# Two-layer transformer trunk: FoX attention, sliding-window attention, convolutional feed-forward blocks

A Trainium2 kernel in raw Bass, and a series of changes to it. Each change is traced through the code, then its result is given.

The kernel streams weights in numbered units through a ring of `RAW` = 4 slots: the sync engine loads `raw`, ScalarE rounds it into `whi`, VectorE writes the remainder into `wlo`, and PE multiplies both against the activations. Each unit raises `w_land`, `hi_ready`, `lo_ready` and `unit_done` in turn, and the conversion of unit u + 4 waits for unit u to be done. Plans such as `fox_plan` and `swa_plan` are lists of steps that the compute engines walk in the same order, each doing its own part of a step, so attention work fills the gaps between weight units. The eight banks of `ps` are shared by projections, transposes, scores and outputs, and counting semaphores release them. The residual stream stays in `xk`, with norm gains, squares and transposes prepared at the borders between blocks.

## The inputs

The reference program's inputs, by name, type and shape:

~~~text
x: float32 [1, 256, 2048]
attn_norm: float32 [2, 2048]
ffn_norm: float32 [2, 2048]
fox_w_in: float32 [1, 2048, 6160]
fox_f_bias: float32 [1, 16]
fox_q_norm: float32 [1, 128]
fox_k_norm: float32 [1, 128]
fox_w_out: float32 [1, 2048, 2048]
swa_w_in: float32 [1, 2048, 2560]
swa_q_norm: float32 [1, 64]
swa_k_norm: float32 [1, 64]
swa_sinks: float32 [1, 32]
swa_w_out: float32 [1, 2048, 2048]
ffn_w_up: float32 [2, 2048, 11264]
ffn_conv_w: float32 [2, 3, 5632]
ffn_conv_b: float32 [2, 5632]
ffn_w_down: float32 [2, 5632, 2048]
~~~

## The kernel

This version passes the check below. Parts that the changes do not touch are left out, as marked.

~~~python
from contextlib import ExitStack
import numpy as np
import concourse.bass as bass
from concourse import mybir
F32 = mybir.dt.float32
F32R = mybir.dt.float32r
ACT = mybir.ActivationFunctionType
ALU = mybir.AluOpType
AX_X = mybir.AxisListType.X
P = 128
D = 2048
T = 256
TT = T // P
KT = D // P
FF = 11 * D // 4
FT = FF // P
LAYERS = 2
EPS = 1e-6
FOX_H, FOX_D = 16, 128
FOX_GROUPS = FOX_H // 4
SWA_H, SWA_KV, SWA_D = 32, 4, 64
SWA_GROUPS = SWA_H // 4
CHUNK = 64
NEG = -1e30
RAW = 4
UNIT = 1024
GROUP4 = 8
DOWN_UNITS = FT // 2
UP_GROUPS = FF // 512
OUT_UNITS = KT * D // UNIT
U_FOX = 0
F_AT = 8
U_FOX_OUT = U_FOX + 24 * FOX_GROUPS + 2
U_FFN = [U_FOX_OUT + OUT_UNITS, 0]
U_SWA = U_FFN[0] + 2 * GROUP4 * UP_GROUPS + 4 * DOWN_UNITS
SWA_CHUNKS = 5
U_SWA_OUT = U_SWA + 8 * SWA_CHUNKS
U_FFN[1] = U_SWA_OUT + OUT_UNITS
U_END = U_FFN[1] + 2 * GROUP4 * UP_GROUPS + 4 * DOWN_UNITS
def constant_table():
    i = np.arange(P)
    parts = {}
    parts["ident"] = np.eye(P)
# ... lines 44 to 50 left out
    parts["sin"] = tokens(np.sin(ang) * np.where(j < half, -1.0, 1.0)[None, :])
    at, cols = {}, 0
    for name, a in parts.items():
        at[name] = (cols, cols + a.shape[1])
        cols += a.shape[1]
    return np.concatenate([a.astype(np.float32) for a in parts.values()], axis=1), at
def trunk(nc, x, attn_norm, ffn_norm, fox_w_in, fox_f_bias, fox_q_norm, fox_k_norm, fox_w_out,
          swa_w_in, swa_q_norm, swa_k_norm, swa_sinks, swa_w_out, ffn_w_up, ffn_conv_w,
# ... lines 59 to 61 left out
    c_rows = nc.dram_tensor("c_rows", (FOX_H, T), F32, kind="Internal").ap()
    with ExitStack() as ctx:
        def sem(name):
            return ctx.enter_context(nc.semaphore(name))
        place = [nc.sbuf_base + (-nc.sbuf_base) % 512]
        def sb(name, shape, dt=F32, at=None):
            size = int(np.prod(shape[1:])) * 4
            size += -size % 32
            if at is None:
                at = place[0]
                place[0] += size
            assert at + size <= nc.sbuf_usable_end, (name, at + size)
            return nc.alloc_sbuf_tensor_at(name, shape, dt, offset=at)
# ... lines 75 to 100 left out
        def rg(name, shape, dt=F32):
            size = int(np.prod(shape[1:])) * 4
            size += -size % 32
            inr[0] += size
            assert inr[0] <= region + FT * 2 * T * 4
            return sb(name, shape, dt, at=inr[0] - size)
# ... lines 107 to 130 left out
        fb = rg("fb", [P, 1])
        qtok = sb("qtok", [P, TT, 4 * FOX_D], at=hf_at)
        kT = sb("kT", [P, 4, T], at=ybuf_at)
        inr[0] = own
        swa_tab = rg("swa_tab", [P, 2, TT, SWA_D])
        rot = rg("rot", [P, 4, TT, SWA_D])
        qw = rg("qw", [P, TT, 8, SWA_D])
        t1 = rg("t1", [P, TT, 8, SWA_D])
# ... lines 139 to 152 left out
        rls = rg("rls", [P, 4, 4])
        nsk = rg("nsk", [P, SWA_GROUPS, 2])
        gq = sb("gq", [P, SWA_D])
        gk = sb("gk", [P, SWA_D])
        sinks = sb("sinks", [P, SWA_H])
        small = sb("small", [FT, 4 * LAYERS, P], at=ybuf_at)
        grow = sb("grow", [KT, 2 * LAYERS, P], at=hf_at)
        ps = ctx.enter_context(nc.psum_tensor("ps", [P, 8, 512], F32))
        w_land = [sem(f"w_land{s}") for s in range(RAW)]
        x_land = [sem(f"x_land{q}") for q in range(4)]
        i_land = sem("i_land")
        c_land = sem("c_land")
        f_land = sem("f_land")
        s_land = sem("s_land")
        o_land = sem("o_land")
        hi_ready = sem("hi_ready")
        lo_ready = sem("lo_ready")
        unit_done = sem("unit_done")
        v_set = sem("v_set")
        p_tab = sem("p_tab")
        v_tab = sem("v_tab")
        g_land = sem("g_land")
        p_xt = sem("p_xt")
        v_x = sem("v_x")
        a_ss = sem("a_ss")
        v_ss = sem("v_ss")
        p_ss = sem("p_ss")
        a_rln = sem("a_rln")
        a_r = sem("a_r")
        a_rlc = sem("a_rlc")
        a_rc = sem("a_rc")
        a_hh = sem("a_hh")
        v_hl = sem("v_hl")
        a_fz = sem("a_fz")
        v_f = sem("v_f")
        a_f = sem("a_f")
        v_c = sem("v_c")
        f_sq = sem("f_sq")
        f_rd = sem("f_rd")
        f_ln = sem("f_ln")
        f_rk = sem("f_rk")
        f_qn = sem("f_qn")
        f_qt = sem("f_qt")
        f_qe = sem("f_qe")
        f_v = sem("f_v")
        b_land = sem("b_land")
        v_bm = sem("v_bm")
        v_gain = sem("v_gain")
        w_sq = sem("w_sq")
        w_rd = sem("w_rd")
        w_ln = sem("w_ln")
        w_rk = sem("w_rk")
        w_qn = sem("w_qn")
        w_t = sem("w_t")
        w_rope = sem("w_rope")
        w_qt = sem("w_qt")
        w_qe = sem("w_qe")
        v_gq = sem("v_gq")
        v_rot = sem("v_rot")
        g_zero = sem("g_zero")
        a_kz = sem("a_kz")
        a_vw = sem("a_vw")
        v_sink = sem("v_sink")
        s_s = sem("s_s")
        s_mx = sem("s_mx")
# ... lines 218 to 243 left out
        v_yr = sem("v_yr")
        v_tap = sem("v_tap")
        a_silu = sem("a_silu")
        a_u = sem("a_u")
        v_up = sem("v_up")
        v_gu = sem("v_gu")
        a_gh = sem("a_gh")
        v_glo = sem("v_glo")
        p_half = sem("p_half")
        v_out = sem("v_out")
        def rows(w, k0, kk, c0, cc):
            return w[k0 * P:(k0 + kk) * P, c0:c0 + cc].rearrange("(k p) c -> p k c", p=P)
        fox_in, swa_in = fox_w_in[0], swa_w_in[0]
        fox_cols = [0, D, 2 * D]
        F0 = 3 * D + FOX_H - P
        OUT_EARLY = 4
        SWA_OUT_EARLY = 12
        FOX_ORDER = [(g, j) for g in range(4) for j in range(8)]
        SWA_ORDER = [(g, j) for js in ((0, 1, 2, 3, 4), (5,), (6, 7)) for g in (0, 1) for j in js] + FOX_ORDER[16:]
        def fox_unit(i):
            return U_FOX + (i if i < F_AT else i + 2)
        def x_after(n, g):
            return 4 * (n - 1) + g + 1
        def fox_plan():
            steps = []
            for p in range(FOX_GROUPS + 1):
                h, a, m = 4 * p, 4 * (p - 1), 2 * p
                new = {7: [("sq", m), ("rd", m), ("ln", m), ("qn", m)],
                       9: [("qt", 2 * m), ("qe", 2 * m)],
                       10: [("qt", 2 * m + 1), ("qe", 2 * m + 1)],
                       15: [("sq", m + 1), ("rd", m + 1), ("ln", m + 1), ("qn", m + 1)],
                       16: [("bm", p)],
                       17: [("qt", 2 * m + 2), ("qe", 2 * m + 2)],
                       18: [("S", h), ("S", h + 1), ("qt", 2 * m + 3), ("qe", 2 * m + 3), ("mx", h), ("mx", h + 1)],
                       19: [("ex", h), ("ex", h + 1)],
                       20: [("S", h + 2), ("S", h + 3), ("pn", h), ("pn", h + 1), ("mx", h + 2), ("mx", h + 3)],
                       21: [("ex", h + 2), ("ex", h + 3)],
                       22: [("PT", h), ("pn", h + 2), ("pn", h + 3)],
                       23: [("PT", h + 1), ("evac_f", p)]}
                old = {0: [("PT", a + 2), ("PV", a), ("oh", a)], 1: [("PT", a + 3), ("PV", a + 1), ("oh", a + 1)],
                       2: [("PV", a + 2), ("oh", a + 2)], 3: [("PV", a + 3), ("oh", a + 3)]}
                first = {0: [("xt", 0, 1), ("prep", 0, 3), ("ss", 0, 2)], 1: [("xt", 0, 2), ("ss", 0, 3)], 3: [("xt", 0, 3)],
                         4: [("tab", 0), ("sum", 0)], 5: [("rcol", 0), ("stats", 0)],
                         7: [("unit", U_FOX + F_AT, "f", 0, 0), ("unit", U_FOX + F_AT + 1, "f", 0, 1)],
                         8: [("gain", 0)], 10: [("f1", 0)], 11: [("f2", 0)], 12: [("send", 0)], 14: [("spread", 0)]}
                for i in range(24 if p < FOX_GROUPS else OUT_EARLY):
                    if p < FOX_GROUPS:
                        steps.append(("unit", fox_unit(24 * p + i), "QKV"[i // 8], p, i % 8))
                        steps += new.get(i, [])
                    else:
                        steps.append(("unit", U_FOX_OUT + i, "o", 0, i))
                    if p == 0:
                        steps += first.get(i, [])
                    else:
                        steps += old.get(i, [])
            return steps
        def swa_plan():
            steps = []
            for slot in range(8 * SWA_CHUNKS + SWA_OUT_EARLY):
                before, after = [], []
                for c in range(1, SWA_CHUNKS):
                    for i in range(4):
                        u, at = 4 * (c - 1) + i, slot - (8 * c + 12 + (2 * i if c < SWA_CHUNKS - 1 else i))
                        before += {1: [("ex2", u), ("pn2", u)], 4: [("oh2", u)]}.get(at, [])
                        after += {0: [("S2", u)], 2: [("PT2", u)], 3: [("PV2", u)]}.get(at, [])
                chain = {0: [("xt", 2, 3), ("prep", 2, 3)], 1: [("rot", 0)], 2: [("sum", 2)], 4: [("rcol", 2)], 9: [("wv", 0)]}.get(slot, [])
                c, at = divmod(slot - 7, 8)
                if 0 <= c < SWA_CHUNKS:
                    chain += {0: [("wsq", c), ("wrd", c)], 1: [("wln", c), ("wqn", c)], 2: [("wr1", c)], 3: [("wr2", c)],
                              4: [("wqt", c), ("wqe", c)]}.get(at, [])
                steps += [s for kind in ("oh2", "ex2", "pn2") for s in before if s[0] == kind]
                if slot < 8 * SWA_CHUNKS:
                    steps.append(("unit", U_SWA + slot, "W", slot // 8, slot % 8))
                else:
                    n = slot - 8 * SWA_CHUNKS
                    steps.append(("unit", U_SWA_OUT + n, "o") + SWA_ORDER[n])
                steps += [s for kind in ("PV2", "PT2", "S2") for s in after if s[0] == kind]
                steps += chain
            return steps
        def border_steps(units, n, last):
            steps, waiting = [], None
            for u, kind, g, j in units:
                if j == last:
                    steps.append(("res", n, g, u))
                steps.append(("unit", u, kind, g, j))
                if n <= 3 and waiting is not None:
                    steps += [("xt", n, waiting), ("prep", n, waiting)]
                    waiting = None
                if n <= 3 and j == last:
                    steps.append(("ss", n, g))
                    waiting = g
            return steps
        def out_plan(base, first, n):
            order = FOX_ORDER if n == 1 else SWA_ORDER
            return border_steps([(base + i, "o") + order[i] for i in range(first, OUT_UNITS)], n, 7)
        def down_plan(layer):
            base = U_FFN[layer] + 16 * UP_GROUPS
            return border_steps([(base + i, "d", i // DOWN_UNITS, i % DOWN_UNITS) for i in range(4 * DOWN_UNITS)],
                                2 * layer + 2, DOWN_UNITS - 1)
        def head_bank(h):
            return 4 + h % 2
        def unit_bank(u):
            return 4 + u % 2
        def key_start(c):
            return (0, 0, CHUNK, 2 * CHUNK)[c]
        def stats_bank(n):
            return 5 if n == 0 else 7
        def stats_no(n):
            return (1, 2, 0, 3)[n]
        def group_bank(kind, g):
            if kind in "QKV":
                return 2 * ((3 * g + "QKV".index(kind)) % 2)
            if kind == "s":
                return (2, 0, 2, 6)[g]
            return 6 if kind == "o" and g == 3 else 2 * (g % 2)
        def swa_tile(c):
            return 4 if c == 0 else 8
        def xt_banks(n, g):
            return (4, 6, 2, 4)[g] if n == 0 else 4
        def proj_banks(u):
            return 6
        def q_chunks(m):
            return qc[:, m % 2, :, :, :]
        def out_half(u, h):
            c0 = 2 * CHUNK * (u % 2)
            return oT[:, 2 * (u // 2):2 * (u // 2) + 2, h, c0:c0 + 2 * CHUNK].rearrange("p f (c t) -> p f c t", c=2)
        def out_acc(u):
            return ps[:, 7, 0:2 * P].rearrange("p (c f t) -> p f c t", c=2, f=2)
        GAIN = (0, 2, 1, 3)
        block = ctx.enter_context(nc.Block())
        @block.sync
        def _(sp):
            def load(u, src, slot):
                n = src.shape[1]
                if not isinstance(u, int) or u >= RAW:
                    sp.wait_ge(lo_ready, u - RAW + 1)
                sp.dma_start(raw[slot][:, :].rearrange("p (k c) -> p k c", k=n), src)\
                    .then_inc(w_land[slot], 16)
            def fox_load(p, i):
                u = fox_unit(24 * p + i)
                load(u, rows(fox_in, 2 * (i % 8), 2, fox_cols[i // 8] + 512 * p, 512), u % RAW)
# ... lines 385 to 425 left out
            ffn_loads(0)
            sp.wait_ge(unit_done, U_SWA - 8)
            sp.dma_start(swa_tab[:, :, :, :].rearrange("p a t d -> p (a t d)"), consts[:, col["cos"][0]:col["sin"][1]]).then_inc(s_land, 16)
            for n in range(8 * SWA_CHUNKS):
# ... lines 430 to 444 left out
        def _(act):
# ... lines 446 to 454 left out
            def conv_hi(u, slot):
                act.wait_ge(w_land[slot], 16 * (u // RAW + 1))
                if u >= RAW:
                    act.wait_ge(unit_done, u - RAW + 1)
                act.activation(whi[slot][:, :], raw[slot][:, :], ACT.Copy).then_inc(hi_ready, 1)
            def conv_hi_loop(first, step, i, j):
                u0 = first + j
                act.wait_ge(w_land[u0 % RAW], (step // RAW * 16) * i + 16 * (u0 // RAW + 1))
                act.wait_ge(unit_done, step * i + (u0 - RAW + 1))
                act.activation(whi[u0 % RAW][:, :], raw[u0 % RAW][:, :], ACT.Copy).then_inc(hi_ready, 1)
            def square_x(n, g):
                c = slice(512 * g, 512 * g + 512)
# ... lines 467 to 476 left out
                last.then_inc(a_ss, 1)
            def prep(n, g):
                for q in range(4):
                    k = 4 * g + q
                    if q % 2 == 0:
                        act.wait_ge(p_xt, 8 * n + k // 2 + 1)
                    act.activation(hs[:, k, 0, :], ps[:, xt_banks(n, g) + q // 2, T * (q % 2):T * (q % 2) + T], ACT.Copy,
                                   scale=gains[:, GAIN[n], k:k + 1]).then_inc(a_hh, 1)
            def stats(n):
                b = stats_bank(n)
                act.wait_ge(p_ss, stats_no(n))
                act.activation(rln[:, :], ps[:, b, 0:T], ACT.Ln, bias=eps[:, 0:1], scale=1.0 / D).then_inc(a_rln, 1)
                act.wait_ge(a_rln, stats_no(n))
                act.activation(rbc[:, :], rln[:, :], ACT.Exp, scale=-0.5).then_inc(a_r, 1)
            def step(s):
# ... lines 492 to 501 left out
                elif kind == "rcol":
                    act.wait_ge(v_ss, n + 1)
                    act.activation(rlc[:, :], ssum[:, :], ACT.Ln, bias=eps[:, 0:1], scale=1.0 / D).then_inc(a_rlc, 1)
                    act.wait_ge(a_rlc, n // 2 + 1)
                    act.activation(rcol[:, :], rlc[:, :], ACT.Exp, scale=-0.5).then_inc(a_rc, 1)
                elif kind == "f1":
                    act.wait_ge(unit_done, U_FOX + F_AT + 2)
                    act.wait_ge(f_land, 4 * 16)
                    act.activation(fe[96:128, :], ps[0:32, 6, 0:T], ACT.Copy)
# ... lines 511 to 524 left out
                elif kind == "sq":
                    m = n
                    b = group_bank("QK"[m % 2], m // 2)
                    act.wait_ge(unit_done, fox_unit(24 * (m // 2) + 8 * (m % 2) + 7) + 1)
                    act.wait_ge(a_rc, 1)
                    act.wait_ge(a_ss, 4)
# ... lines 531 to 550 left out
                elif kind == "evac_f":
                    act.wait_ge(unit_done, fox_unit(24 * n + 23) + 1)
                    if n:
                        act.wait_ge(p_pv, 4 * n)
                    b = group_bank("V", n)
                    for t in range(TT):
                        last = act.activation(vt[:, t, :], ps[:, b + t, :], ACT.Copy, scale=rcol[:, t:t + 1])
                    last.then_inc(f_v, 1)
                elif kind == "wsq":
                    b, w = group_bank("W", n), SWA_D * swa_tile(n)
                    act.wait_ge(unit_done, U_SWA + 8 * n + 8)
                    act.wait_ge(a_rc, 2)
                    act.wait_ge(a_ss, 12)
                    if n:
                        act.wait_ge(w_rd, n)
                    for t in range(TT):
                        last = act.activation(sqj[:, t, 0:w], ps[:, b + t, 0:w], ACT.Square, scale=rcol[:, t:t + 1])
                    last.then_inc(w_sq, 1)
                elif kind == "wln":
                    h = TT * swa_tile(n)
                    act.wait_ge(w_rd, n + 1)
                    act.activation(lnw[:, 0:h], ssw[:, 0:h], ACT.Ln, bias=eps[:, 0:1], scale=1.0 / SWA_D).then_inc(w_ln, 1)
                    act.wait_ge(w_ln, n + 1)
                    if n:
                        act.wait_ge(w_qn, n)
                    act.activation(rw[:, :, 0:swa_tile(n)], lnw[:, 0:h].rearrange("p (t h) -> p t h", t=TT), ACT.Exp,
                                   scale=-0.5).then_inc(w_rk, 1)
                elif kind == "wqe":
                    act.wait_ge(w_qt, n + 1)
                    if n == 0:
                        act.wait_ge(g_zero, 2)
                        kzp = kz[:, :, :, :].rearrange("p (f h) a t -> p f h a t", h=2)
                        for half in range(2):
                            src = ps[SWA_D * half:SWA_D * half + SWA_D, 0, :].rearrange("p (f t) -> p f t", f=2)
                            act.activation(kzp[0:SWA_D, :, half, 0, :], src, ACT.Copy)
                            last = act.activation(kzp[SWA_D:P, :, half, 1, :], src, ACT.Copy)
                        last.then_inc(a_kz, 1)
                    else:
                        for g in (2 * n - 2, 2 * n - 1):
                            if g >= 2:
                                act.wait_ge(s_s, 2 * g - 2)
                            act.activation(q_chunks(g).rearrange("p c f t -> p f c t"),
                                           ps[:, group_bank("W", n) + g % 2, :].rearrange("p (f c t) -> p f c t", f=2, t=CHUNK),
                                           ACT.Copy).then_inc(w_qe, 1)
                elif kind == "wv":
                    act.wait_ge(unit_done, U_SWA + 8)
                    act.wait_ge(a_rc, 2)
                    act.wait_ge(g_zero, 2)
                    act.wait_ge(w_qn, 1)
                    for t in range(TT):
                        act.activation(vb[:, 2 * t, :, SWA_D:2 * SWA_D],
                                       ps[:, t, T:2 * T].rearrange("p (h d) -> p h d", d=SWA_D),
                                       ACT.Copy, scale=rcol[:, t:t + 1]).then_inc(a_vw, 1)
                    act.wait_ge(a_vw, 2)
                    act.activation(vb[0:CHUNK, 1, :, SWA_D:2 * SWA_D], vb[CHUNK:P, 0, :, SWA_D:2 * SWA_D], ACT.Copy)
                    act.activation(vb[CHUNK:P, 1, :, SWA_D:2 * SWA_D], vb[0:CHUNK, 2, :, SWA_D:2 * SWA_D],
                                   ACT.Copy).then_inc(a_v, 1)
                elif kind == "ex":
                    act.wait_ge(v_nm, n + 1)
                    if n >= 4:
                        act.wait_ge(p_pt, n - 3)
                    r = n % 4
                    act.activation(pr[:, r, 0:P], sc[:, n % 2, 0:P], ACT.Exp, bias=nm[:, r, 0:1], accum_out=ls[:, r, 0:1])
                    act.activation(pr[:, r, P:3 * P], sc[:, n % 2, P:3 * P], ACT.Exp, bias=nm[:, r, 1:2],
                                   accum_out=ls[:, r, 1:2]).then_inc(a_ex, 1)
                elif kind == "PT":
                    act.wait_ge(p_pt, n + 1)
# ... lines 618 to 620 left out
                elif kind == "oh":
                    act.wait_ge(p_pv, n + 1)
                    act.activation(oT[:, n, 0, :], ps[:, head_bank(n), 0:T], ACT.Copy).then_inc(a_oh, 1)
                elif kind == "ex2":
                    r, b = n % 4, unit_bank(n)
                    act.wait_ge(s_nm, n + 1)
# ... lines 627 to 634 left out
                    act.activation(ess[:, r, :], sds[:, r, :], ACT.Exp).then_inc(s_ex, 1)
                elif kind == "PT2":
                    act.wait_ge(s_pt, n + 1)
                    if n >= 2:
                        act.wait_ge(s_pv, n - 1)
                    act.activation(pTs[:, n % 2, :, :], ps[:, 6, :].rearrange("p (e r) -> p e r", e=4),
                                   ACT.Copy).then_inc(s_ptc, 1)
                elif kind == "oh2":
                    act.wait_ge(s_pv, n + 1)
                    act.activation(out_half(n, 0), out_acc(n), ACT.Copy).then_inc(s_oh, 1)
            def ffn(layer):
                base, it0 = U_FFN[layer], UP_GROUPS * layer
                def up_group(i, first):
                    for j in range(16):
                        conv_hi_loop(base + RAW, 16, i, j)
# ... lines 650 to 654 left out
                        if j == 7:
                            act.wait_ge(unit_done, 16 * i + (base + 8))
                            act.wait_ge(v_tap, 3 * i + (3 * it0 + 1))
                            act.activation(gbuf[:, :, 2:T + 2], ps[:, 0:4, 0:T], ACT.Copy).then_inc(a_g, 1)
# ... lines 659 to 661 left out
                        if j == 15:
                            act.wait_ge(unit_done, 16 * i + (base + 16))
                            act.wait_ge(v_glo, i + (it0 + 1))
                            act.activation(hf[:, :, :], ps[:, 4:8, 0:T], ACT.Copy).then_inc(a_u, 1)
# ... lines 666 to 673 left out
            act.wait_ge(v_tab, 1)
            prep(0, 0)
            conv_hi(0, 0)
            conv_hi(1, 1)
            square_x(0, 0)
            prep(0, 1)
            conv_hi(2, 2)
            conv_hi(3, 3)
            square_x(0, 1)
            prep(0, 2)
            for s in fox_plan() + out_plan(U_FOX_OUT, OUT_EARLY, 1):
                step(s)
# ... lines 686 to 690 left out
        def _(pool):
            pool.wait_ge(unit_done, U_SWA)
            pool.memset(vb[:, :, :, 0:SWA_D], 0.0)
            pool.memset(vb[:, :, :, 2 * SWA_D:3 * SWA_D], 0.0)
            pool.memset(prs[:, :, 0:2, CHUNK:P], 0.0)
            pool.memset(kz[0:SWA_D, :, 1, :], 0.0).then_inc(g_zero, 1)
            pool.wait_ge(g_zero, 1)
            pool.memset(kz[SWA_D:P, :, 0, :], 0.0).then_inc(g_zero, 1)
        @block.vector
        def _(dve):
            tt = dve.tensor_tensor
            def conv_lo(u):
                slot = u % RAW
                dve.wait_ge(hi_ready, u + 1)
                if U_FOX + F_AT <= u < U_FOX + F_AT + 2:
                    cols = lambda buf, c: buf[slot][:, :].rearrange("p (k c) -> p k c", c=P)[:, :, c:c + FOX_H]
                    tt(cols(whi, FOX_H), cols(raw, P - FOX_H), cols(whi, P - FOX_H).bitcast(F32), ALU.subtract).then_inc(lo_ready, 1)
                    return
                tt(wlo[slot][:, :], raw[slot][:, :], whi[slot][:, :].bitcast(F32), ALU.subtract).then_inc(lo_ready, 1)
            def conv_lo_loop(first, step_, i, j):
                u0 = first + j
                slot = u0 % RAW
                dve.wait_ge(hi_ready, step_ * i + (u0 + 1))
                tt(wlo[slot][:, :], raw[slot][:, :], whi[slot][:, :].bitcast(F32), ALU.subtract).then_inc(lo_ready, 1)
            def residual(n, g, u):
                b = group_bank(("o", "d", "s", "d")[n - 1], g)
                c = slice(512 * g, 512 * g + 512)
                if n == 4 and g == 3:
                    for t in range(TT):
                        dve.wait_ge(p_half if t == 0 else unit_done, 1 if t == 0 else u + 1)
                        tt(xk[:, t, c], xk[:, t, c], ps[:, b + t, :], ALU.add).then_inc(v_out, 1)
                else:
                    dve.wait_ge(unit_done, u + 1)
                    tt(xk[:, :, c], xk[:, :, c], ps[:, b:b + 2, :], ALU.add).then_inc(v_x, 1)
            def prep(n, g):
                for q in range(4):
                    k = 4 * g + q
                    if q % 2 == 0:
                        dve.wait_ge(a_hh, KT * n + k + 2)
                    dve.scalar_tensor_tensor(hs[:, k, 1, :], ps[:, xt_banks(n, g) + q // 2, T * (q % 2):T * (q % 2) + T],
                                             gains[:, GAIN[n], k:k + 1], hs[:, k, 0, :].bitcast(F32),
                                             ALU.mult, ALU.subtract).then_inc(v_hl, 1)
            def step(s):
                kind, n = s[0], s[1]
                if kind == "unit":
                    if n + RAW < U_END:
                        conv_lo(n + RAW)
                elif kind == "res":
                    residual(n, s[2], s[3])
                elif kind == "prep":
                    prep(n, s[2])
                elif kind == "tab":
                    dve.wait_ge(p_tab, 2)
                    dve.tensor_copy(conv[:, :, :, :], ps[:, 6, 0:8 * FT].rearrange("p (l w f) -> p l w f", l=LAYERS, w=4)).then_inc(v_tab, 1)
                elif kind == "sum":
                    dve.wait_ge(a_ss, 4 * n + 4)
                    dve.reduce_sum(ssum[:, :], ssp[:, :, :], AX_X).then_inc(v_ss, 1)
                elif kind == "f1":
                    r = slice(96, 128)
                    dve.wait_ge(a_fz, 1)
                    tt(fz[r, :], fz[r, :], ps[r, 6, T:2 * T], ALU.add).then_inc(v_f, 1)
                    dve.wait_ge(v_f, 1)
                    tt(fz[r, :], fz[r, :], fe[r, :], ALU.add).then_inc(v_f, 1)
                    dve.wait_ge(v_f, 2)
                    dve.wait_ge(a_r, 1)
                    dve.wait_ge(f_land, 4 * 16)
                    tt(fz[r, :], fz[r, :], rbc[r, :], ALU.mult).then_inc(v_f, 1)
                    dve.wait_ge(v_f, 3)
                    dve.tensor_scalar(fz[r, :], fz[r, :], fb[r, 0:1], None, ALU.add).then_inc(v_f, 1)
                    dve.wait_ge(v_f, 4)
                    dve.memset(fz[96:112, :], 0.0).then_inc(v_f, 1)
                    dve.wait_ge(v_f, 5)
# ... lines 763 to 766 left out
                    dve.tensor_scalar(fz[r, :], fz[r, :], 0.0, None, ALU.min).then_inc(v_f, 1)
                elif kind == "gain":
                    dve.wait_ge(f_land, 4 * 16)
                    dve.tensor_scalar(qg[:, :], qg0[:, :], FOX_D ** -0.5, None, ALU.mult).then_inc(v_gain, 1)
                elif kind == "f2":
                    r = slice(96, 128)
                    dve.wait_ge(v_f, 8)
# ... lines 774 to 776 left out
                    dve.tensor_tensor_scan(nc_k[r, :], ones_t[r, :], fz[r, :], 0.0, ALU.mult, ALU.add).then_inc(v_c, 1)
                elif kind == "rd":
                    dve.wait_ge(f_sq, n + 1)
                    if n:
                        dve.wait_ge(f_ln, n)
                    dve.reduce_sum(ssh[:, :], sqj[:, :, :].rearrange("p t (h d) -> p (t h) d", d=FOX_D), AX_X).then_inc(f_rd, 1)
                elif kind == "qn":
                    b = group_bank("QK"[n % 2], n // 2)
                    dve.wait_ge(f_rk, n + 1)
# ... lines 786 to 821 left out
                elif kind == "wqn":
# ... lines 823 to 827 left out
                    for t in range(TT):
                        last = dve.scalar_tensor_tensor(qw[:, t, 0:h, :], ps[:, b + t, 0:SWA_D * h].rearrange("p (h d) -> p h d", d=SWA_D),
                                                        rcol[:, t:t + 1], rw[:, t, 0:h, None].to_broadcast([P, h, SWA_D]),
                                                        ALU.mult, ALU.mult)
                    last.then_inc(w_qn, 1)
                elif kind == "wr1":
                    h, half, i = swa_tile(n), SWA_D // 2, 2 if n else 0
                    dve.wait_ge(w_qn, n + 1)
                    dve.wait_ge(v_rot, 2)
                    if n:
# ... lines 838 to 841 left out
                    tt(t2[:, :, 0:h, 0:half], qw[:, :, 0:h, half:], wide(rot[:, i + 1, :, 0:half], half), ALU.mult)
                    tt(t2[:, :, 0:h, half:], qw[:, :, 0:h, 0:half], wide(rot[:, i + 1, :, half:], half), ALU.mult).then_inc(w_t, 1)
                elif kind == "wr2":
                    h = swa_tile(n)
# ... lines 846 to 892 left out
            def ffn(layer):
                base, it0 = U_FFN[layer], UP_GROUPS * layer
                rms4 = rbc[:, None, :].to_broadcast([P, 4, T])
                def up_group(i, first):
                    for j in range(16):
                        conv_lo_loop(base + RAW, 16, i, j)
# ... lines 899 to 945 left out
            dve.wait_ge(p_tab, 1)
            dve.tensor_copy(gains[:, :, :], ps[:, 2, 0:4 * KT].rearrange("p (n k) -> p n k", k=KT)).then_inc(v_tab, 1)
            prep(0, 0)
            conv_lo(0)
# ... lines 950 to 961 left out
        def _(pe):
            def mm_hi(slot, kj, f, width, moving, bank, first, last=False):
                c = (kj * width + f) * P
                return pe.matmul(ps[:, bank, :], whi[slot][:, c:c + P], moving.rearrange("p h t -> p (h t)"),
                                 start=first, stop=last)
            def mm_lo(slot, kj, f, width, moving, bank, last):
                c = (kj * width + f) * P
                return pe.matmul(ps[:, bank, 0:T], wlo[slot][:, c:c + P], moving[:, 0, :], start=False, stop=last)
            def mm_x(slot, w, kj, src, h, t, bank, first, last):
                return pe.matmul(ps[:, bank + t, :], src[:, h, t * P:(t + 1) * P], w[slot][:, 512 * kj:512 * kj + 512],
                                 start=first, stop=last)
            def token_unit(s):
# ... lines 974 to 978 left out
                for k in (2 * j, 2 * j + 1):
# ... lines 980 to 985 left out
                    elif kind == "W" and g == 0:
                        pe.wait_ge(v_hl, 2 * KT + k + 1)
                    elif kind == "Q" and g == 0:
                        pe.wait_ge(v_hl, k + 1)
                    elif kind == "d" and g == 0:
                        pe.wait_ge(v_glo, UP_GROUPS * (0 if u < U_SWA else 1) + k // 4 + 2)
                if u == U_END - 1:
                    pe.wait_ge(lo_ready, u + 1)
                    for t in range(TT):
                        for kj in range(2):
# ... lines 996 to 998 left out
                            last = mm_x(slot, wlo, kj, src(k), 0, t, b, False, kj == 1)
                        last.then_inc(unit_done if t else p_half, 1)
                    return
                pe.wait_ge(hi_ready, u + 1)
# ... lines 1003 to 1008 left out
                for kj in range(2):
                    k = 2 * j + kj
                    for t in range(TT):
                        last = mm_x(slot, wlo, kj, src(k), 0, t, b, False, k == ends - 1)
                last.then_inc(unit_done, 1)
            def free_group(s):
                _, u, kind, g, j = s
# ... lines 1016 to 1028 left out
                if n == 3:
                    if g < 3:
                        pe.wait_ge(*((w_qe, 6), (w_qe, 8), (v_x, x_after(3, 0)))[g])
                    else:
                        pe.wait_ge(s_ptc, KT)
                        pe.wait_ge(s_ol, KT)
                    return
                if g >= 2:
# ... lines 1037 to 1047 left out
            def transposes(n, g):
                if n:
                    pe.wait_ge(v_x, x_after(n, g))
                    pe.wait_ge(v_hl, KT * n + 4 * g - (4 if g == 0 else 0))
                    if n == 2 and g == 0:
                        pe.wait_ge(v_up, UP_GROUPS + 1)
# ... lines 1054 to 1064 left out
            def unit(s):
# ... lines 1066 to 1073 left out
                for kj in range(8):
                    k = 8 * j + kj
                    pe.wait_ge(v_hl, k + 1)
                    last = mm_hi(slot, kj, 0, 1, hs[:, k, :, :], b, k == 0, k == KT - 1)
                last.then_inc(unit_done, 1)
            def step(s):
                kind, n = s[0], s[1]
# ... lines 1081 to 1175 left out
            def mean_square(n):
                b = stats_bank(n)
                pe.wait_ge(v_ss, n + 1)
                for t in range(TT):
                    last = pe.matmul(ps[:, b, t * P:(t + 1) * P], ssum[:, t:t + 1].to_broadcast([P, P]), ident[:, :],
                                     start=True, stop=True)
                last.then_inc(p_ss, 1)
            def ffn(layer):
                base, it0, n0 = U_FFN[layer], UP_GROUPS * layer, KT * (2 * layer + 1)
                pe.wait_ge(v_x, x_after(2 * layer + 1, 2))
                def up_group(i, first):
                    for j in range(16):
                        b = 4 * (j // 8)
# ... lines 1189 to 1205 left out
                        for kj, f in order:
                            k = 2 * (j % 8) + kj
                            last = mm_lo(slot, kj, f, 4, hs[:, k, :, :], b + f, k == KT - 1)
                        last.then_inc(unit_done, 1)
                        if first and j == 0:
                            transposes(2 * layer + 1, 3)
# ... lines 1212 to 1228 left out
_INS = ["x", "attn_norm", "ffn_norm", "fox_w_in", "fox_f_bias", "fox_q_norm", "fox_k_norm", "fox_w_out",
        "swa_w_in", "swa_q_norm", "swa_k_norm", "swa_sinks", "swa_w_out", "ffn_w_up", "ffn_conv_w",
        "ffn_conv_b", "ffn_w_down"]
def kernel(**inputs):
# ... lines 1233 to 1236 left out
    for name in _INS:
        a = np.ascontiguousarray(inputs[name])
        arrays[f"in_{name}"] = a
        args.append(nc.dram_tensor(f"in_{name}", a.shape, mybir.dt.from_np(a.dtype), kind="ExternalInput").ap())
    args.append(nc.dram_tensor("out_x", (1, T, D), F32, kind="ExternalOutput").ap())
# ... lines 1242 to 1245 left out
~~~

## The check

Each version is built for the chip and then run in the instruction-level simulator with its race detector on. The run must end, and the outputs must be finite and agree with the reference within bounds. A version can fail by a data race (a PSUM bank conflict among them), a semaphore race, a deadlock, NaN or inf, wrong values, a read of memory that it has not written, or a refusal by the build. The simulator fills memory that was never written with NaN and refuses most reads of bytes that still belong to an earlier tile.

## Change 1, to the kernel above

~~~diff
--- before.py
+++ after.py
@@ -22,6 +22,8 @@
 SWA_GROUPS = SWA_H // 4
 CHUNK = 64
 NEG = -1e30
+WARM = 11
+FILL = 4
 RAW = 4
 UNIT = 1024
 GROUP4 = 8
@@ -168,6 +170,7 @@
         hi_ready = sem("hi_ready")
         lo_ready = sem("lo_ready")
         unit_done = sem("unit_done")
+        up_hi = sem("up_hi")
         v_set = sem("v_set")
         p_tab = sem("p_tab")
         v_tab = sem("v_tab")
@@ -259,7 +262,7 @@
         OUT_EARLY = 4
         SWA_OUT_EARLY = 12
         FOX_ORDER = [(g, j) for g in range(4) for j in range(8)]
-        SWA_ORDER = [(g, j) for js in ((0, 1, 2, 3, 4), (5,), (6, 7)) for g in (0, 1) for j in js] + FOX_ORDER[16:]
+        SWA_ORDER = [(g, j) for g in (0, 1) for j in range(6)] + [(g, j) for g in (0, 1) for j in (6, 7)] + FOX_ORDER[16:]
         def fox_unit(i):
             return U_FOX + (i if i < F_AT else i + 2)
         def x_after(n, g):
@@ -303,7 +306,7 @@
                 before, after = [], []
                 for c in range(1, SWA_CHUNKS):
                     for i in range(4):
-                        u, at = 4 * (c - 1) + i, slot - (8 * c + 12 + (2 * i if c < SWA_CHUNKS - 1 else i))
+                        u, at = 4 * (c - 1) + i, slot - (8 * c + 12 + i)
                         before += {1: [("ex2", u), ("pn2", u)], 4: [("oh2", u)]}.get(at, [])
                         after += {0: [("S2", u)], 2: [("PT2", u)], 3: [("PV2", u)]}.get(at, [])
                 chain = {0: [("xt", 2, 3), ("prep", 2, 3)], 1: [("rot", 0)], 2: [("sum", 2)], 4: [("rcol", 2)], 9: [("wv", 0)]}.get(slot, [])
~~~

The change adds `WARM`, `FILL` and `up_hi`, runs `j` 0 to 5 unbroken per group in `SWA_ORDER`, and spaces every chunk's attention units one slot apart. Two things are to be checked: whether `ps` banks 4 to 7 and `pTs` are released before the next unit reuses them, and whether `oh2` of unit 11 precedes the `(0, 5)` output unit that reads its `oT`.

With `S2` of a unit u in slot s, `ex2` and `pn2` stand ahead of the weight unit of s+1, `PT2` behind that of s+2, `PV2` behind that of s+3, and `oh2` ahead of that of s+4. Scores sit in bank 4 + u % 2, which `S2` of u+2 takes in s+2, after `ex2` of u. Bank 6 is copied to `pTs` in the `PT2` step of s+2 and overwritten by u+1 in s+3. Bank 7 is emptied by `oh2` ahead of the weight unit of s+4, and `PV2` of u+1 comes behind it. `pTs` has two halves; `act.wait_ge(s_pv, n - 1)` makes the copy of u+2, in s+4, wait for `PV2` of u, in s+3. Every release stands earlier in the shared list than its reuse.

Unit 11 has `S2` in slot 24 + 12 + 3 = 39, `PV2` in 42 and `oh2` in 43. `(0, 5)` is entry 5 of the order, slot 45. PE has passed `PV2` 11 and ScalarE's `oh2` 11 precedes the conversions of slots 43 to 45, so that unit's operand is supplied.

Verdict: it passes the check.

Result: the version passed the check.

## Change 2, to the kernel above

~~~diff
--- before.py
+++ after.py
@@ -259,7 +259,7 @@
         OUT_EARLY = 4
         SWA_OUT_EARLY = 12
         FOX_ORDER = [(g, j) for g in range(4) for j in range(8)]
-        SWA_ORDER = [(g, j) for js in ((0, 1, 2, 3, 4), (5,), (6, 7)) for g in (0, 1) for j in js] + FOX_ORDER[16:]
+        SWA_ORDER = [(g, j) for g in (0, 1) for j in range(6)] + [(g, j) for g in (0, 1) for j in (6, 7)] + FOX_ORDER[16:]
         def fox_unit(i):
             return U_FOX + (i if i < F_AT else i + 2)
         def x_after(n, g):
@@ -300,25 +300,26 @@
         def swa_plan():
             steps = []
             for slot in range(8 * SWA_CHUNKS + SWA_OUT_EARLY):
-                before, after = [], []
+                first, later = [], []
                 for c in range(1, SWA_CHUNKS):
                     for i in range(4):
-                        u, at = 4 * (c - 1) + i, slot - (8 * c + 12 + (2 * i if c < SWA_CHUNKS - 1 else i))
-                        before += {1: [("ex2", u), ("pn2", u)], 4: [("oh2", u)]}.get(at, [])
-                        after += {0: [("S2", u)], 2: [("PT2", u)], 3: [("PV2", u)]}.get(at, [])
-                chain = {0: [("xt", 2, 3), ("prep", 2, 3)], 1: [("rot", 0)], 2: [("sum", 2)], 4: [("rcol", 2)], 9: [("wv", 0)]}.get(slot, [])
-                c, at = divmod(slot - 7, 8)
-                if 0 <= c < SWA_CHUNKS:
-                    chain += {0: [("wsq", c), ("wrd", c)], 1: [("wln", c), ("wqn", c)], 2: [("wr1", c)], 3: [("wr2", c)],
-                              4: [("wqt", c), ("wqe", c)]}.get(at, [])
-                steps += [s for kind in ("oh2", "ex2", "pn2") for s in before if s[0] == kind]
+                        u, at = 4 * (c - 1) + i, slot - (8 * c + 11 + i)
+                        first += {1: [("ex2", u)], 2: [("pn2", u)], 4: [("oh2", u)]}.get(at, [])
+                        later += {0: [("S2", u)], 2: [("PT2", u)], 3: [("PV2", u)]}.get(at, [])
+                steps += [s for kind in ("oh2", "pn2", "ex2") for s in first if s[0] == kind]
                 if slot < 8 * SWA_CHUNKS:
                     steps.append(("unit", U_SWA + slot, "W", slot // 8, slot % 8))
                 else:
                     n = slot - 8 * SWA_CHUNKS
                     steps.append(("unit", U_SWA_OUT + n, "o") + SWA_ORDER[n])
-                steps += [s for kind in ("PV2", "PT2", "S2") for s in after if s[0] == kind]
-                steps += chain
+                steps += {0: [("xt", 2, 3), ("prep", 2, 3)], 1: [("rot", 0)], 2: [("sum", 2)], 4: [("rcol", 2)]}.get(slot, [])
+                c, at = divmod(slot - 7, 8)
+                if 0 <= c < SWA_CHUNKS:
+                    steps += {0: [("wsq", c), ("wrd", c), ("wln", c), ("wqn", c)], 1: [("wr1", c)], 2: [("wr2", c)],
+                              3: [("wqt", c), ("wqe", c)]}.get(at, [])
+                if slot == 8:
+                    steps.append(("wv", 0))
+                steps += [s for kind in ("PV2", "PT2", "S2") for s in later if s[0] == kind]
             return steps
         def border_steps(units, n, last):
             steps, waiting = [], None
@@ -596,7 +597,6 @@
                     act.wait_ge(unit_done, U_SWA + 8)
                     act.wait_ge(a_rc, 2)
                     act.wait_ge(g_zero, 2)
-                    act.wait_ge(w_qn, 1)
                     for t in range(TT):
                         act.activation(vb[:, 2 * t, :, SWA_D:2 * SWA_D],
                                        ps[:, t, T:2 * T].rearrange("p (h d) -> p h d", d=SWA_D),
~~~

The change reorders `SWA_ORDER`, rebuilds `swa_plan` with earlier, closer attention steps, and drops the `w_qn` wait from `wv`. Two things are to be checked: whether `wv` may read `ps` banks 0 and 1 without being ordered after `wqn`, and whether every wait in the new step order is met by a step that the other engines reach first.

`group_bank("W", 0)` is 0, so VectorE's `wqn` 0 reads `ps[:, b + t, 0:SWA_D * h]`, columns 0 to 255 of banks 0 and 1. ScalarE's `wv` reads `ps[:, t, T:2 * T]`, columns 256 to 511 of the same banks, on the same partitions. The Trainium skill, on its page "PSUM — Partial Sum Buffer", states that two engines in one bank and quadrant collide, reads against reads and disjoint columns included.

`wqn` 0 needs `rw`, which ScalarE's `wln` writes in slot 7. ScalarE then does one conversion and reaches `wv` in slot 8. The waits that remain there are `unit_done` 402, `a_rc` 2 and `g_zero` 2, and the conversion waits for `w_land` and `unit_done`. PE's unit 402 uses weights whose `conv_lo` ran in slot 4. None of these counts comes from `wqn`, so both engines may be in bank 0 together.

The step order itself closes: `wqe` of chunk c stands in slot 8c + 10, its first `S2` in 8c + 11, and `oh2` 11 in slot 42 precedes `(0, 5)` in 45. The unordered reads of bank 0 remain.

Verdict: it fails with a data race.

Result: the version failed with a data race.

~~~text
PsumBankConflict: PSUM bank conflict (core 0): DVE READ(ps) and the earlier Activation READ(ps) both use PSUM bank 0, partitions 0-31, and nothing orders them: the earlier instruction is Activation instruction #669 and engine DVE is only synchronized with Activation instructions through #667. Two engines may not access one 2048-byte PSUM bank within the same 32-partition quadrant at the same time, reads included and whether or not their bytes overlap (here partitions 0-127 on Activation and 0-127 on DVE): the bank is one single-ported RAM per partition and the hardware does not arbitrate. On trn2 the NEFF runs to completion and NRT reports TRAINIUM_NC_ERROR_TYPE_PSUM_COLLISION (NRT_EXEC_COMPLETED_WITH_ERR, code 1004), a colliding read can return corrupted data and a colliding Activation or DVE write is mostly dropped; measured for every pairing of a PE write, an Activation read or write and a DVE read or write in one block, clean across quadrants and across banks. Order the two with a semaphore wait, or put them on different banks. (neuron-cc's scheduler fences such pairs, in a pass concourse does not run; Tile serializes the accesses to each PSUM bank.)
[cut]
~~~

## Change 3, on top of change 1

This one passes the check and is taken as given; a later change starts from it.

~~~diff
--- before.py
+++ after.py
@@ -22,8 +22,6 @@
 SWA_GROUPS = SWA_H // 4
 CHUNK = 64
 NEG = -1e30
-WARM = 11
-FILL = 4
 RAW = 4
 UNIT = 1024
 GROUP4 = 8
@@ -170,7 +168,6 @@
         hi_ready = sem("hi_ready")
         lo_ready = sem("lo_ready")
         unit_done = sem("unit_done")
-        up_hi = sem("up_hi")
         v_set = sem("v_set")
         p_tab = sem("p_tab")
         v_tab = sem("v_tab")
~~~

## Change 4, on top of change 1

~~~diff
--- before.py
+++ after.py
@@ -303,25 +303,26 @@
         def swa_plan():
             steps = []
             for slot in range(8 * SWA_CHUNKS + SWA_OUT_EARLY):
-                before, after = [], []
+                first, later = [], []
                 for c in range(1, SWA_CHUNKS):
                     for i in range(4):
-                        u, at = 4 * (c - 1) + i, slot - (8 * c + 12 + i)
-                        before += {1: [("ex2", u), ("pn2", u)], 4: [("oh2", u)]}.get(at, [])
-                        after += {0: [("S2", u)], 2: [("PT2", u)], 3: [("PV2", u)]}.get(at, [])
-                chain = {0: [("xt", 2, 3), ("prep", 2, 3)], 1: [("rot", 0)], 2: [("sum", 2)], 4: [("rcol", 2)], 9: [("wv", 0)]}.get(slot, [])
-                c, at = divmod(slot - 7, 8)
-                if 0 <= c < SWA_CHUNKS:
-                    chain += {0: [("wsq", c), ("wrd", c)], 1: [("wln", c), ("wqn", c)], 2: [("wr1", c)], 3: [("wr2", c)],
-                              4: [("wqt", c), ("wqe", c)]}.get(at, [])
-                steps += [s for kind in ("oh2", "ex2", "pn2") for s in before if s[0] == kind]
+                        u, at = 4 * (c - 1) + i, slot - (8 * c + 11 + i)
+                        first += {1: [("ex2", u)], 2: [("pn2", u)], 4: [("oh2", u)]}.get(at, [])
+                        later += {0: [("S2", u)], 2: [("PT2", u)], 3: [("PV2", u)]}.get(at, [])
+                steps += [s for kind in ("oh2", "pn2", "ex2") for s in first if s[0] == kind]
                 if slot < 8 * SWA_CHUNKS:
                     steps.append(("unit", U_SWA + slot, "W", slot // 8, slot % 8))
                 else:
                     n = slot - 8 * SWA_CHUNKS
                     steps.append(("unit", U_SWA_OUT + n, "o") + SWA_ORDER[n])
-                steps += [s for kind in ("PV2", "PT2", "S2") for s in after if s[0] == kind]
-                steps += chain
+                steps += {0: [("xt", 2, 3), ("prep", 2, 3)], 1: [("rot", 0)], 2: [("sum", 2)], 4: [("rcol", 2)]}.get(slot, [])
+                c, at = divmod(slot - 7, 8)
+                if 0 <= c < SWA_CHUNKS:
+                    steps += {0: [("wsq", c), ("wrd", c), ("wln", c), ("wqn", c)], 1: [("wr1", c)], 2: [("wr2", c)],
+                              3: [("wqt", c), ("wqe", c)]}.get(at, [])
+                if slot == 8:
+                    steps.append(("wv", 0))
+                steps += [s for kind in ("PV2", "PT2", "S2") for s in later if s[0] == kind]
             return steps
         def border_steps(units, n, last):
             steps, waiting = [], None
~~~

The change rebuilds `swa_plan`, starting `S2` one slot earlier, moving `pn2` a slot behind `ex2`, compressing the projection chain and placing it ahead of `PV2`, `PT2` and `S2`. Two things are to be checked: whether `wv`, still waiting on `w_qn`, finishes with `ps` banks 0 and 1 before `wqt` 0 overwrites bank 0, and whether each `S2` follows the `wqe` that fills its `qc`.

`wv` reads `ps[:, t, T:2 * T]` in banks 0 and 1, and `wqt` 0 fills bank 0, from which `wqe` 0 reads. `act.wait_ge(w_qn, 1)` holds `wv`, in slot 8, behind VectorE's `wqn` 0 of slot 7. After its two copies `wv` executes `act.wait_ge(a_vw, 2)`, so both reads of `ps` are complete before ScalarE converts unit 407 in slot 9. VectorE's `conv_lo(407)` waits for `hi_ready` 408, `wr2` 0 stands behind it in the same slot, and `wqt` 0 transposes the rotated values in slot 10. That chain puts the overwrite after the reads.

`wqe` of chunk c stands in slot 8c + 10, and `S2` of its four units in slots 8c + 11 to 8c + 14: slot 18 against 19 to 22 for chunk 1, slot 42 against 43 to 46 for chunk 4. In the other direction `act.wait_ge(s_s, 2 * g - 2)` guards the refill of `qc`. The largest count, 12 for `g` = 7, is reached by `S2` 11 in slot 38, four slots ahead of `wqe` 4. Both directions are ordered without a circle.

Verdict: it passes the check.

Result: the version passed the check.

## Change 5, to the kernel above

~~~diff
--- before.py
+++ after.py
@@ -711,6 +711,7 @@
                 u0 = first + j
                 slot = u0 % RAW
                 dve.wait_ge(hi_ready, step_ * i + (u0 + 1))
+                dve.wait_ge(unit_done, step_ * i + (u0 - RAW + 1))
                 tt(wlo[slot][:, :], raw[slot][:, :], whi[slot][:, :].bitcast(F32), ALU.subtract).then_inc(lo_ready, 1)
             def residual(n, g, u):
                 b = group_bank(("o", "d", "s", "d")[n - 1], g)
@@ -722,8 +723,8 @@
                 else:
                     dve.wait_ge(unit_done, u + 1)
                     tt(xk[:, :, c], xk[:, :, c], ps[:, b:b + 2, :], ALU.add).then_inc(v_x, 1)
-            def prep(n, g):
-                for q in range(4):
+            def prep(n, g, part=range(4)):
+                for q in part:
                     k = 4 * g + q
                     if q % 2 == 0:
                         dve.wait_ge(a_hh, KT * n + k + 2)
@@ -741,6 +742,7 @@
                     prep(n, s[2])
                 elif kind == "tab":
                     dve.wait_ge(p_tab, 2)
+                    dve.tensor_copy(gains[:, 2:4, :], ps[:, 6, 8 * FT:8 * FT + 2 * KT].rearrange("p (n k) -> p n k", k=KT))
                     dve.tensor_copy(conv[:, :, :, :], ps[:, 6, 0:8 * FT].rearrange("p (l w f) -> p l w f", l=LAYERS, w=4)).then_inc(v_tab, 1)
                 elif kind == "sum":
                     dve.wait_ge(a_ss, 4 * n + 4)
~~~

The change adds a `unit_done` wait to `conv_lo_loop`, a `part` argument to VectorE's `prep`, and a copy from `ps` bank 6 into `gains[:, 2:4, :]` in `tab`. Two things are to be checked: whether `unit_done` can reach the awaited count before that `conv_lo_loop` step completes, and whether `ps[:, 6, 8 * FT:8 * FT + 2 * KT]` holds the rows meant for `gains` at that copy.

In `conv_lo_loop` the new wait asks for `unit_done` at `step_ * i + (u0 - RAW + 1)`. `conv_hi_loop` makes ScalarE wait for the same count before the activation that raises `hi_ready`, and VectorE waits for that `hi_ready` first. The count has therefore been reached, and the wait adds no dependence. `part` defaults to `range(4)`, so `prep` walks the same four tiles.

The prologue copies `ps[:, 2, 0:4 * KT]`, 64 columns of bank 2, into all of `gains`. The diff's copy in `tab` then overwrites rows 2 and 3 from bank 6, columns 352 to 383. The table taken for `conv` ends before column 352. `xt_banks(0, 1)` is 6, and `prep` reads columns 256 to 511 of that bank as the transposed input tile k = 5, so columns 352 to 383 are tokens 96 to 127 of `x`. The diff adds no matmul that puts gains there.

`GAIN` is `(0, 2, 1, 3)`: `prep` for n = 1 and n = 3 scales by rows 2 and 3. Both feed-forward inputs are thus multiplied by input values in place of `ffn_norm`, and the output is finite but wrong.

Verdict: it gives wrong values.

Result: the version gave wrong values.

~~~text
output 0 (1, 256, 2048): relative error 6.431e-01 (under 2e-2 is asked for); farthest at (0, 114, 417): -2.7117466926574707 for 1.4142627716064453
~~~

## Change 6, on top of change 3

~~~diff
--- before.py
+++ after.py
@@ -259,7 +259,7 @@
         OUT_EARLY = 4
         SWA_OUT_EARLY = 12
         FOX_ORDER = [(g, j) for g in range(4) for j in range(8)]
-        SWA_ORDER = [(g, j) for g in (0, 1) for j in range(6)] + [(g, j) for g in (0, 1) for j in (6, 7)] + FOX_ORDER[16:]
+        SWA_ORDER = [(g, j) for js in ((0, 1, 2, 3, 4), (5,), (6, 7)) for g in (0, 1) for j in js] + FOX_ORDER[16:]
         def fox_unit(i):
             return U_FOX + (i if i < F_AT else i + 2)
         def x_after(n, g):
~~~

The change restores the `SWA_ORDER` that runs `j` 0 to 4 for groups 0 and 1, then `j` 5, then 6 and 7, keeping the one-slot spacing in `swa_plan`. Two things are to be checked: whether `wqe` has raised `w_qe` to 8 before group 1's first unit needs its banks, and whether each output unit follows the `oh2` steps that fill its `oT`.

Group 1's first unit, `(1, 0)`, is entry 5 and runs in slot 45. `group_bank("s", 1)` is 0, the banks that chunk 4 of the projection used, and `free_group` waits there for `w_qe` 8. Each `wqe` from 1 to 4 adds two; the last stands in slot 7 + 32 + 4 = 43. Its own `s_s` waits ask for 10 and 12, and `S2` 11 stands in slot 24 + 12 + 3 = 39. PE does `wqt` 4 in slot 43 as well, so `w_qe` reaches 8 without anything from slot 45. Group 0 needs 6, given in slot 35, and starts in slot 40.

By `out_half`, output unit `(g, j)` reads attention units 2j and 2j + 1. Units 8 and 9 have `oh2` in slots 40 and 41, and `(0, 4)` runs in slot 44. Units 10 and 11 have `oh2` in slots 42 and 43, while `(0, 5)` and `(1, 5)` run in slots 50 and 51. Units 12 to 15 have `oh2` in slots 48 to 51, and j = 6 and 7 come only from entry 12 on, behind the whole plan. Every `PV2` stands one slot before its `oh2`, so each operand precedes its reader.

Verdict: it passes the check.

Result: the version passed the check.
